# A change to a kernel

A Trainium2 kernel in Tile for eight cores. Each change is traced through the code before it is run; then its result is given, and at the end why.

## The inputs

From the reference program:

~~~python
D_MODEL = 1024
BATCH = 1
SEQ = 2048
DEPTH = 1
PLE_DIM = 256
D_MIX_SSD = D_MODEL
D_MIX_CONV = D_MODEL
D_MIX = D_MIX_SSD + D_MIX_CONV
SSD_HEAD_DIM = 64
SSD_HEADS = D_MIX_SSD // SSD_HEAD_DIM
SSD_GROUPS = 2
HEADS_PER_GROUP = SSD_HEADS // SSD_GROUPS
D_STATE = 64
SSD_CONV_W = 4
CHUNK = 128
SSD_CONV_DIM = D_MIX_SSD + 2 * SSD_GROUPS * D_STATE
SC_CONV_W = 3
IN_SPLITS = [SSD_CONV_DIM, SSD_HEADS, D_MIX_SSD, D_MIX_CONV, D_MIX_CONV, D_MIX_CONV, D_MIX_CONV]
IN_COLS = sum(IN_SPLITS)
EPS = 1e-6
kernel_name = "hybrid_ssd_shortconv_parallel_heads"
_drawn_inputs = setup_float32
def setup_float32(seed: int = 0) -> dict:
    key = jax.random.key(0)
    ks = jax.random.split(key, 16)
    f32 = jnp.float32
    x = jax.random.normal(ks[0], (BATCH, SEQ, D_MODEL), f32)
    p = jax.random.normal(ks[1], (DEPTH, BATCH, SEQ, PLE_DIM), f32)
    norm_pre = 1.0 + 0.05 * jax.random.normal(ks[2], (DEPTH, D_MODEL), f32)
    norm_post = 1.0 + 0.05 * jax.random.normal(ks[3], (DEPTH, D_MODEL), f32)
    w_in = jax.random.normal(ks[4], (DEPTH, D_MODEL, IN_COLS), f32) * D_MODEL ** -0.5
    ssd_conv_w = jax.random.normal(ks[5], (DEPTH, SSD_CONV_W, SSD_CONV_DIM), f32) * SSD_CONV_W ** -0.5
    ssd_conv_b = 0.02 * jax.random.normal(ks[6], (DEPTH, SSD_CONV_DIM), f32)
    dt0 = jnp.exp(jax.random.uniform(ks[7], (DEPTH, SSD_HEADS), f32,
                                     math.log(1e-3), math.log(1e-1)))
    dt_bias = dt0 + jnp.log(-jnp.expm1(-dt0))
    a_log = jnp.log(jax.random.uniform(ks[8], (DEPTH, SSD_HEADS), f32, 1.0, 16.0))
    d_skip = 1.0 + 0.05 * jax.random.normal(ks[9], (DEPTH, SSD_HEADS), f32)
    ssd_norm = 1.0 + 0.05 * jax.random.normal(ks[10], (DEPTH, D_MIX_SSD), f32)
    sc_conv_w = jax.random.normal(ks[11], (DEPTH, SC_CONV_W, D_MIX_CONV), f32) * SC_CONV_W ** -0.5
    w_out = jax.random.normal(ks[12], (DEPTH, D_MIX, D_MODEL), f32) * D_MIX ** -0.5
    w_ple_gate = jax.random.normal(ks[13], (DEPTH, D_MODEL, D_MODEL), f32) * D_MODEL ** -0.5
    w_ple_proj = jax.random.normal(ks[14], (DEPTH, PLE_DIM, D_MODEL), f32) * (0.5 * PLE_DIM ** -0.5)
    return {"x": x, "p": p, "norm_pre": norm_pre, "norm_post": norm_post, "w_in": w_in,
            "ssd_conv_w": ssd_conv_w, "ssd_conv_b": ssd_conv_b, "dt_bias": dt_bias,
            "a_log": a_log, "d_skip": d_skip, "ssd_norm": ssd_norm, "sc_conv_w": sc_conv_w,
            "w_out": w_out, "w_ple_gate": w_ple_gate, "w_ple_proj": w_ple_proj}
def setup_float32(seed=0):
    import zlib
    import numpy as np
    out = dict(_drawn_inputs(seed))
    spreads = {}
    factors = {'ssd_conv_b': 3.442}
    for name, (base, spread) in spreads.items():
        noise = np.random.default_rng([zlib.crc32(name.encode()), seed]).standard_normal(out[name].shape)
        drawn = base * np.exp(spread * noise) if base else spread * noise
        out[name] = __import__('jax').numpy.asarray(drawn.astype(out[name].dtype))
    for name, factor in factors.items():
        out[name] = (out[name] * factor).astype(out[name].dtype)
    return out
def setup_inputs():
    return {k: jnp.asarray(v).astype(jnp.bfloat16) for k, v in setup_float32(0).items()}
~~~

## The kernel

This version passes the check below.

~~~python
import numpy as np
import concourse.bass as bass
import concourse.tile as tile
from concourse import mybir
_CORES = 8
BF = mybir.dt.bfloat16
F32 = mybir.dt.float32
ACTF = mybir.ActivationFunctionType
ALU = mybir.AluOpType
L = 256
HALO = 4
LX = L + HALO
D = 1024
KT = D // 128
EPS = 1e-6
C_XS, C_B, C_C, C_DT, C_Z, C_H, C_SB, C_SC, C_ZS = 0, 1024, 1152, 1280, 1296, 2320, 3344, 4368, 5392
def input_shard_spec():
    eight = ("core_a", "core_b", "hbm")
    return {"p": (None, None, eight, None)}
def kernel(tc: tile.TileContext, ins: dict, outs: list) -> None:
    nc = tc.nc
    V, A, G, PE, SP = nc.vector, nc.scalar, nc.gpsimd, nc.tensor, nc.sync
    groups = [list(range(_CORES))]
    out = outs[0]
    x_in = ins["x"][0]
    p_in = ins["p"][0, 0]
    w_in = ins["w_in"][0].rearrange("(k p) c -> p k c", p=128)
    w_out = ins["w_out"][0].rearrange("(k p) c -> p k c", p=128)
    w_gate = ins["w_ple_gate"][0].rearrange("(k p) c -> p k c", p=128)
    w_proj = ins["w_ple_proj"][0].rearrange("(k p) c -> p k c", p=128)
    sel = np.zeros((48, 16, 128), np.float32)
    sel2 = np.zeros((48, 8, 128), np.float32)
    for h in range(16):
        for base in (0, 32):
            sel[base + h, h, :] = 1.0
            sel2[base + h, h % 8, 64 * (h // 8):64 * (h // 8) + 64] = 1.0
    import ml_dtypes
    bf = ml_dtypes.bfloat16
    sel_d = nc.inline_tensor(np.concatenate([sel.reshape(48, -1), sel2.reshape(48, -1)], 1).astype(bf), name="selc")
    tri = (np.arange(128)[None, :] >= np.arange(128)[:, None]).astype(np.float32)
    cb_np = np.concatenate([tri, np.eye(128, dtype=np.float32), np.full((128, 128), 1.0 / 512, np.float32)], 1)
    cbf_d = nc.inline_tensor(cb_np.astype(bf), name="cbfc")
    cf_np = np.concatenate([np.eye(128, dtype=np.float32), np.ones((128, 128), np.float32),
                            np.tile(np.array([[0.] + [1.] * 7 + [-0.5]], np.float32), (128, 1))], 1)
    cf_d = nc.inline_tensor(cf_np, name="cf32c")
    pid_sp = nc.sync.partition_id()
    pid_v = nc.vector.partition_id()
    from contextlib import ExitStack
    with ExitStack() as es:
        pool = es.enter_context(tc.sbuf_pool(name="main", bufs=1))
        wpool = es.enter_context(tc.sbuf_pool(name="wst", bufs=8))
        work = es.enter_context(tc.sbuf_pool(name="work", bufs=3))
        pj = es.enter_context(tc.psum_pool(name="pj", bufs=4))
        tp = es.enter_context(tc.psum_pool(name="tp", bufs=2))
        sp = es.enter_context(tc.psum_pool(name="sp", bufs=2))
        xt = pool.tile([128, 2, D], BF, name="xt")
        xh = pool.tile([HALO, D], BF, name="xh")
        SP.dma_start(out=xt[:], in_=x_in[bass.ds(pid_sp * L, L), :].rearrange("(c p) d -> p c d", p=128))
        SP.dma_start(out=xh[:], in_=x_in[bass.ds((pid_sp * L + (2048 - HALO)) % 2048, HALO), :])
        cbf = pool.tile([128, 384], BF, name="cbf")
        cf = pool.tile([128, 265], F32, name="cf")
        G.dma_start(out=cbf[:], in_=cbf_d[:, :])
        G.dma_start(out=cf[:], in_=cf_d[:, :])
        triu, identb, ones512 = cbf[:, 0:128], cbf[:, 128:256], cbf[:, 256:384]
        identf, onesf, hmask, nhalf = cf[:, 0:128], cf[:, 128:256], cf[:, 256:264], cf[:, 264:265]
        praw = pool.tile([128, 128], BF, name="praw")
        V.memset(praw[:], 0.0)
        rowv = lambda name, k: ins[name][0].rearrange("(t p) -> t p", p=128) if k == 1 else ins[name][0].rearrange("k (t p) -> (k t) p", p=128)
        G.dma_start(out=praw[0:40, :], in_=ins["ssd_conv_w"][0].rearrange("k (t p) -> (k t) p", p=128))
        G.dma_start(out=praw[40:50, :], in_=rowv("ssd_conv_b", 1))
        G.dma_start(out=praw[50:58, :], in_=rowv("norm_pre", 1))
        G.dma_start(out=praw[58:66, :], in_=rowv("ssd_norm", 1))
        G.dma_start(out=praw[66:90, :], in_=ins["sc_conv_w"][0].rearrange("k (t p) -> (k t) p", p=128))
        dsk = pool.tile([128, 2], BF, name="dsk")
        G.dma_start(out=dsk[96:104, :], in_=ins["d_skip"][0].rearrange("(t q) -> t q", q=2))
        hb = pool.tile([16, 2], BF, name="hb")
        G.dma_start(out=hb[:, 0:1], in_=ins["dt_bias"][0].rearrange("(h o) -> h o", o=1))
        G.dma_start(out=hb[:, 1:2], in_=ins["a_log"][0].rearrange("(h o) -> h o", o=1))
        selt = pool.tile([48, 24, 128], BF, name="selt")
        G.dma_start(out=selt[:], in_=sel_d[:, :].rearrange("k (h m) -> k h m", m=128))
        pt = pool.tile([128, 2, 256], BF, name="pt")
        def wload(c0, n, name):
            t = wpool.tile([128, KT, 512], BF, name=name, tag="w")
            SP.dma_start(out=t[:, :, 0:n], in_=w_in[:, :, c0:c0 + n])
            return t
        wB = wload(C_B, 272, "wB")
        wxs = [wload(C_XS + 512 * i, 512, "wxs") for i in range(2)]
        G.dma_start(out=pt[:], in_=p_in.rearrange("(c p) d -> p c d", p=128))
        npost = pool.tile([128, D], BF, name="npost")
        G.dma_start(out=npost[:], in_=ins["norm_post"][0:1, :].partition_broadcast(128) if False else ins["norm_post"][0].partition_broadcast(128))
        V.tensor_copy(out=praw[96:104, :].rearrange("t (q j) -> t q j", q=2),
                      in_=dsk[96:104, :].unsqueeze(2).to_broadcast([8, 2, 64]))
        pp_ps = tp.tile([128, 128], BF, name="pp_ps", tag="tp")
        PE.transpose(out=pp_ps[:], in_=praw[:], identity=identb)
        par = pool.tile([128, 128], F32, name="par")
        V.tensor_copy(out=par[:], in_=pp_ps[:])
        cw = lambda k, t: par[:, k * 10 + t:k * 10 + t + 1]
        cbias = lambda t: par[:, 40 + t:41 + t]
        ssn = lambda t: par[:, 58 + t:59 + t]
        scw = lambda k, t: par[:, 66 + k * 8 + t:67 + k * 8 + t]
        dskp = lambda t: par[:, 96 + t:97 + t]
        xnT = pool.tile([128, KT, LX], BF, name="xnT")
        junk = pool.tile([128, D], BF, name="junk")
        st = pool.tile([128, 16], F32, name="st")
        xn = pool.tile([128, 2, D], BF, name="xn", tag="xn")
        xhn = pool.tile([HALO, D], BF, name="xhn")
        def rstd_of(dst, src, n):
            V.tensor_scalar(out=dst, in0=src, scalar1=1.0 / n, scalar2=EPS, op0=ALU.mult, op1=ALU.add)
            G.tensor_tensor(out=dst, in0=dst, in1=nhalf[0:dst.shape[0], :], op=ALU.pow)
        npre_b = par[:, 50:58]
        A.activation(out=junk[0:HALO, :], in_=xh[:], func=ACTF.Square, accum_out=st[0:HALO, 2:3])
        rstd_of(st[0:HALO, 5:6], st[0:HALO, 2:3], D)
        V.tensor_scalar(out=xhn[:], in0=xh[:], scalar1=st[0:HALO, 5:6], scalar2=hmask[0:HALO, bass.ds(pid_v, 1)], op0=ALU.mult, op1=ALU.mult)
        for c in range(2):
            A.activation(out=junk[:], in_=xt[:, c, :], func=ACTF.Square, accum_out=st[:, c:c + 1])
            rstd_of(st[:, 3 + c:4 + c], st[:, c:c + 1], D)
            V.tensor_scalar(out=xn[:, c, :], in0=xt[:, c, :], scalar1=st[:, 3 + c:4 + c], scalar2=None, op0=ALU.mult)
            ps = tp.tile([128, KT, 128], BF, name="xT_ps", tag="tp")
            for k in range(KT):
                PE.transpose(out=ps[:, k, :], in_=xn[:, c, k * 128:(k + 1) * 128], identity=identb)
            V.tensor_tensor(out=xnT[:, :, HALO + c * 128:HALO + (c + 1) * 128], in0=ps[:],
                            in1=npre_b.unsqueeze(2).to_broadcast([128, KT, 128]), op=ALU.mult)
        psh = tp.tile([128, KT, HALO], BF, name="xh_ps", tag="tp")
        for k in range(KT):
            PE.transpose(out=psh[:, k, :], in_=xhn[:, k * 128:(k + 1) * 128], identity=identb[0:HALO, 0:HALO])
        V.tensor_tensor(out=xnT[:, :, 0:HALO], in0=psh[:], in1=npre_b.unsqueeze(2).to_broadcast([128, KT, HALO]), op=ALU.mult)
        def proj(w, co, m, halo=True, name="pj"):
            ps = pj.tile([128, 512], F32, name=name, tag="pj")
            n0 = 0 if halo else HALO
            for k in range(KT):
                PE.matmul(out=ps[0:m, n0:LX], lhsT=w[:, k, co:co + m], rhs=xnT[:, k, n0:LX], start=(k == 0), stop=(k == KT - 1))
            return ps
        dtp = proj(wB, 256, 16, halo=False, name="dt_ps")
        TR = pool.tile([80, L], F32, name="TR")
        V.memset(TR[:], 0.0)
        hbf = pool.tile([16, 4], F32, name="hbf")
        V.tensor_copy(out=hbf[:, 0:2], in_=hb[:])
        A.activation(out=TR[0:16, :], in_=dtp[0:16, HALO:LX], func=ACTF.Softplus, bias=hbf[:, 0:1])
        A.activation(out=hbf[:, 2:3], in_=hbf[:, 1:2], func=ACTF.Exp)
        adt = pool.tile([16, L], F32, name="adt")
        V.tensor_scalar(out=adt[:], in0=TR[0:16, :], scalar1=hbf[:, 2:3], scalar2=-1.0, op0=ALU.mult, op1=ALU.mult)
        cs = pool.tile([16, L], F32, name="cs")
        ds = pool.tile([16, L], F32, name="ds")
        for c in range(2):
            sl = slice(c * 128, (c + 1) * 128)
            V.tensor_tensor_scan(out=cs[:, sl], data0=onesf[0:16, :], data1=adt[:, sl], initial=0.0, op0=ALU.mult, op1=ALU.add)
            A.activation(out=ds[:, sl], in_=cs[:, sl], func=ACTF.Exp, scale=-1.0, bias=cs[:, c * 128 + 127:c * 128 + 128])
        cs2 = pool.tile([48, L], BF, name="cs2")
        V.memset(cs2[:], 0.0)
        V.tensor_copy(out=cs2[0:16, :], in_=cs[:])
        V.tensor_tensor(out=cs2[32:48, :], in0=cs[:], in1=cs2[0:16, :], op=ALU.subtract)
        V.tensor_tensor(out=TR[32:48, :], in0=ds[:], in1=TR[0:16, :], op=ALU.mult)
        V.tensor_copy(out=TR[64:80, :], in_=cs[:])
        TS = pool.tile([128, 2, 80], F32, name="TS")
        tsp = sp.tile([128, 2, 80], F32, name="tsp", tag="sp")
        for c in range(2):
            PE.transpose(out=tsp[:, c, :], in_=TR[:, c * 128:(c + 1) * 128], identity=identf[0:80, 0:80])
        V.tensor_copy(out=TS[:], in_=tsp[:])
        diff = pool.tile([128, 2, 16, 128], F32, name="diff", tag="d16")
        E = pool.tile([128, 2, 16, 128], BF, name="E")
        for hp in range(8):
            ps = sp.tile([128, 2, L], F32, name="cs_ps", tag="sp")
            for q in range(2):
                PE.matmul(out=ps[:, q, :], lhsT=selt[:, 2 * hp + q, :], rhs=cs2[:], start=True, stop=True)
            for q in range(2):
                for c in range(2):
                    h = 2 * hp + q
                    V.tensor_scalar(out=diff[:, c, h, :], in0=ps[:, q, c * 128:(c + 1) * 128],
                                    scalar1=TS[:, c, 64 + h:65 + h], scalar2=0.0, op0=ALU.subtract, op1=ALU.min)
        for c in range(2):
            A.activation(out=E[:, c], in_=diff[:, c], func=ACTF.Exp)
        ecs = pool.tile([128, 8, L], BF, name="ecs")
        Dt = pool.tile([128, 2, 8], F32, name="Dt")
        for jp in range(4):
            ps = sp.tile([128, 2, L], F32, name="ecs_ps", tag="sp")
            for q in range(2):
                PE.matmul(out=ps[:, q, :], lhsT=selt[:, 16 + 2 * jp + q, :], rhs=cs2[:], start=True, stop=True)
            A.activation(out=ecs[:, 2 * jp:2 * jp + 2, :], in_=ps[:], func=ACTF.Exp)
            A.activation(out=Dt[:, :, 2 * jp:2 * jp + 2], in_=ps[:].rearrange("p q (c l) -> p c q l", c=2)[:, :, :, 127], func=ACTF.Exp)
        xsT = pool.tile([128, 8, L], BF, name="xsT")
        BT = pool.tile([128, L], BF, name="BT")
        CT = pool.tile([128, L], BF, name="CT")
        def conv_silu(ps, t, dst):
            acc = work.tile([128, L], F32, name="cacc", tag="f1")
            A.activation(out=acc[:], in_=ps[:, HALO:LX], func=ACTF.Copy, scale=cw(3, t))
            for k in (2, 1, 0):
                sh = 3 - k
                V.scalar_tensor_tensor(out=acc[:], in0=ps[:, HALO - sh:LX - sh], scalar=cw(k, t), in1=acc[:], op0=ALU.mult, op1=ALU.add)
            A.activation(out=dst, in_=acc[:], func=ACTF.Silu, bias=cbias(t))
        conv_silu(proj(wB, 0, 128), 8, BT[:])
        conv_silu(proj(wB, 128, 128), 9, CT[:])
        for t in range(8):
            conv_silu(proj(wxs[t // 4], (t % 4) * 128, 128), t, xsT[:, t, :])
        cbm = pool.tile([128, 2, 2, 128], BF, name="cbm")
        for g in range(2):
            ps = sp.tile([128, 2, 128], F32, name="cb_ps", tag="sp")
            for c in range(2):
                sl = slice(c * 128, (c + 1) * 128)
                PE.matmul(out=ps[:, c, :], lhsT=BT[64 * g:64 * g + 64, sl], rhs=CT[64 * g:64 * g + 64, sl], start=True, stop=True)
            V.tensor_tensor(out=cbm[:, g], in0=ps[:], in1=triu.unsqueeze(1).to_broadcast([128, 2, 128]), op=ALU.mult)
        Bs = pool.tile([128, 2, 128], BF, name="Bs")
        bps = tp.tile([128, 2, 128], BF, name="b_ps", tag="tp")
        for c in range(2):
            PE.transpose(out=bps[:, c, :], in_=BT[:, c * 128:(c + 1) * 128], identity=identb)
        V.tensor_copy(out=Bs[:], in_=bps[:])
        xd = pool.tile([128, 2, 16, 64], BF, name="xd", tag="xd")
        xdd = pool.tile([128, 2, 16, 64], BF, name="xdd", tag="xdd")
        S = []
        for c in range(2):
            ps = tp.tile([128, 16, 64], BF, name="xs_ps", tag="tp")
            for t in range(8):
                PE.transpose(out=ps[:, 2 * t:2 * t + 2, :].rearrange("p q j -> p (q j)"), in_=xsT[:, t, c * 128:(c + 1) * 128], identity=identb)
            V.tensor_tensor(out=xdd[:, c], in0=ps[:], in1=TS[:, c, 32:48].unsqueeze(2).to_broadcast([128, 16, 64]), op=ALU.mult)
            V.tensor_tensor(out=xd[:, c], in0=ps[:], in1=TS[:, c, 0:16].unsqueeze(2).to_broadcast([128, 16, 64]), op=ALU.mult)
            sps = sp.tile([128, 8, 64], F32, name="st_ps", tag="sp")
            for g in range(2):
                PE.matmul(out=sps[64 * g:64 * g + 64], lhsT=Bs[:, c, 64 * g:64 * g + 64], rhs=xdd[:, c, 8 * g:8 * g + 8, :], start=True, stop=True)
            S.append(sps)
        S0 = pool.tile([128, 8, 64], F32, name="S0")
        A.activation(out=S0[:], in_=S[0][:], func=ACTF.Copy)
        snd = pool.tile([128, 528], BF, name="snd")
        s1 = pool.tile([128, 8, 64], F32, name="s1")
        V.tensor_tensor(out=s1[:], in0=S0[:], in1=Dt[:, 1].unsqueeze(2).to_broadcast([128, 8, 64]), op=ALU.mult)
        V.tensor_tensor(out=snd[:, 0:512].rearrange("p (j q) -> p j q", j=8), in0=s1[:], in1=S[1][:], op=ALU.add)
        V.tensor_tensor(out=snd[:, 512:528].bitcast(F32), in0=Dt[:, 0], in1=Dt[:, 1], op=ALU.mult)
        R = pool.tile([128, _CORES, 528], BF, name="R")
        with tc.collective(replica_groups=groups, shared_outs=[R[:]], sems=1) as cc:
            (recv,) = cc.sems
            inc = cc.remote_dma_broadcast_einops(R[:], snd[:], remote_sem=recv, repeat="R p f -> S p R f")
            cc.wait_inc(recv, inc, acquire=[R[:]])
        zs = pool.tile([128, 8, L], BF, name="zs")
        for i in range(2):
            w = wload(C_Z + 512 * i, 512, "wz")
            for q in range(4):
                ps = proj(w, q * 128, 128, halo=False)
                A.activation(out=zs[:, 4 * i + q, :], in_=ps[:, HALO:LX], func=ACTF.Silu)
        for c in range(2):
            for g in range(2):
                V.tensor_tensor(out=E[:, c, 8 * g:8 * g + 8, :], in0=E[:, c, 8 * g:8 * g + 8, :],
                                in1=cbm[:, g, c, :].unsqueeze(1).to_broadcast([128, 8, 128]), op=ALU.mult)
        V.tensor_tensor(out=ecs[:], in0=ecs[:], in1=CT[:].unsqueeze(1).to_broadcast([128, 8, L]), op=ALU.mult)
        epst = pool.tile([128, 1], F32, name="epst")
        V.memset(epst[:], EPS)
        ymix = pool.tile([128, 16, L], BF, name="ymix")
        def sc_tiles(i):
            wh = wload(C_H + 512 * i, 512, "wh")
            wc = wload(C_SC + 512 * i, 512, "wc")
            wb = wload(C_SB + 512 * i, 512, "wb")
            wz = wload(C_ZS + 512 * i, 512, "wzs")
            for q in range(4):
                t = 4 * i + q
                hps = proj(wh, q * 128, 128)
                hs = work.tile([128, LX], BF, name="hs", tag="hs")
                A.activation(out=hs[:], in_=hps[:, 0:LX], func=ACTF.Copy)
                cps = proj(wc, q * 128, 128)
                u = work.tile([128, LX], BF, name="u", tag="u")
                V.tensor_tensor(out=u[:], in0=cps[:, 0:LX], in1=hs[:], op=ALU.mult)
                va = work.tile([128, L], F32, name="va", tag="f1")
                A.activation(out=va[:], in_=u[:, HALO:LX], func=ACTF.Copy, scale=scw(2, t))
                for k in (1, 0):
                    sh = 2 - k
                    V.scalar_tensor_tensor(out=va[:], in0=u[:, HALO - sh:LX - sh], scalar=scw(k, t), in1=va[:], op0=ALU.mult, op1=ALU.add)
                bps_ = proj(wb, q * 128, 128, halo=False)
                vb = work.tile([128, L], BF, name="vb", tag="vb")
                V.tensor_tensor(out=vb[:], in0=bps_[:, HALO:LX], in1=va[:], op=ALU.mult)
                zps = proj(wz, q * 128, 128, halo=False)
                zz = work.tile([128, L], BF, name="zz", tag="zz")
                A.activation(out=zz[:], in_=zps[:, HALO:LX], func=ACTF.Silu)
                V.tensor_tensor(out=ymix[:, 8 + t, :], in0=vb[:], in1=zz[:], op=ALU.mult)
        sc_tiles(0)
        wp = pool.tile([128, 2, D], BF, name="wp")
        sc_tiles(1)
        SP.dma_start(out=wp[:], in_=w_proj)
        def wload4(src, i, name):
            t = wpool.tile([128, 4, D], BF, name=name, tag="w")
            SP.dma_start(out=t[:], in_=src[:, 4 * i:4 * i + 4, :])
            return t
        wo = [wload4(w_out, i, "wo") for i in range(4)]
        wg = [wload4(w_gate, i, "wg") for i in range(2)]
        Pall = pool.tile([128, _CORES, 8, 64], F32, name="Pall", tag="d16")
        V.memset(Pall[:, 0], 0.0)
        Rs = lambda r: R[:, r, 0:512].rearrange("p (j q) -> p j q", j=8)
        V.tensor_copy(out=Pall[:, 1], in_=Rs(0))
        for r in range(1, 7):
            V.tensor_tensor(out=Pall[:, r + 1], in0=Pall[:, r], in1=R[:, r, 512:528].bitcast(F32).unsqueeze(2).to_broadcast([128, 8, 64]), op=ALU.mult)
            V.tensor_tensor(out=Pall[:, r + 1], in0=Pall[:, r + 1], in1=Rs(r), op=ALU.add)
        prev = pool.tile([128, 2, 8, 64], BF, name="prev")
        pf = pool.tile([128, 8, 64], F32, name="pf")
        V.tensor_copy(out=pf[:], in_=Pall[:, bass.ds(pid_v, 1)].rearrange("p o j q -> p (o j) q"))
        V.tensor_copy(out=prev[:, 0], in_=pf[:])
        V.tensor_tensor(out=pf[:], in0=pf[:], in1=Dt[:, 0].unsqueeze(2).to_broadcast([128, 8, 64]), op=ALU.mult)
        V.tensor_tensor(out=prev[:, 1], in0=pf[:], in1=S0[:], op=ALU.add)
        yz = pool.tile([128, 8, L], BF, name="yz", tag="xdd")
        sq = pool.tile([128, 8, L], BF, name="sq", tag="xn")
        for b in range(4):
            ps = sp.tile([128, 2, L], F32, name="y_ps", tag="sp")
            for tt in range(2):
                for q in range(2):
                    h = 2 * (2 * b + tt) + q
                    for c in range(2):
                        PE.matmul(out=ps[64 * q:64 * q + 64, tt, c * 128:(c + 1) * 128], lhsT=xd[:, c, h, :], rhs=E[:, c, h, :],
                                  start=(tt == 0 and c == 0), stop=False, skip_group_check=True)
            for tt in range(2):
                for q in range(2):
                    h = 2 * (2 * b + tt) + q
                    g, j = h // 8, h % 8
                    for c in range(2):
                        PE.matmul(out=ps[64 * q:64 * q + 64, tt, c * 128:(c + 1) * 128], lhsT=prev[64 * g:64 * g + 64, c, j, :],
                                  rhs=ecs[64 * g:64 * g + 64, j, c * 128:(c + 1) * 128], start=False, stop=True, skip_group_check=True)
            for tt in range(2):
                t = 2 * b + tt
                yt = work.tile([128, L], F32, name="yt", tag="f1")
                V.scalar_tensor_tensor(out=yt[:], in0=xsT[:, t, :], scalar=dskp(t), in1=ps[:, tt, :], op0=ALU.mult, op1=ALU.add)
                V.tensor_tensor(out=yz[:, t, :], in0=yt[:], in1=zs[:, t, :], op=ALU.mult)
                A.activation(out=sq[:, t, :], in_=yz[:, t, :], func=ACTF.Square)
        rs = pool.tile([128, 2, L], F32, name="rs")
        ssp = sp.tile([128, 2, L], F32, name="ss_ps", tag="sp")
        for g in range(2):
            for i in range(4):
                PE.matmul(out=ssp[:, g, :], lhsT=ones512, rhs=sq[:, 4 * g + i, :], start=(i == 0), stop=(i == 3))
        A.preload_act_table_set("natural_log_exp_and_others")
        A.activation(out=rs[:], in_=ssp[:], func=ACTF.Ln, bias=epst[:])
        A.activation(out=rs[:], in_=rs[:], func=ACTF.Exp, scale=-0.5)
        for g in range(2):
            for i in range(4):
                t = 4 * g + i
                V.scalar_tensor_tensor(out=ymix[:, t, :], in0=yz[:, t, :], scalar=ssn(t), in1=rs[:, g, :], op0=ALU.mult, op1=ALU.mult)
        pT = pool.tile([128, 2, L], BF, name="pT")
        pps = tp.tile([128, 2, L], BF, name="pT_ps", tag="tp")
        for c in range(2):
            for k in range(2):
                PE.transpose(out=pps[:, k, c * 128:(c + 1) * 128], in_=pt[:, c, k * 128:(k + 1) * 128], identity=identb)
        V.tensor_copy(out=pT[:], in_=pps[:])
        ple = pool.tile([128, 2, D], BF, name="ple")
        for c in range(2):
            for n in range(2):
                ps = pj.tile([128, 512], F32, name="ple_ps", tag="pj")
                for k in range(2):
                    PE.matmul(out=ps[:], lhsT=pT[:, k, c * 128:(c + 1) * 128], rhs=wp[:, k, n * 512:(n + 1) * 512], start=(k == 0), stop=(k == 1))
                A.activation(out=ple[:, c, n * 512:(n + 1) * 512], in_=ps[:], func=ACTF.Copy, scale=0.5)
        x2 = pool.tile([128, 2, D], BF, name="x2", tag="xd")
        x2T = pool.tile([128, 2, KT, 128], BF, name="x2T")
        st2 = pool.tile([128, 2, 4], F32, name="st2")
        for c in range(2):
            mp = []
            for n in range(2):
                ps = pj.tile([128, 512], F32, name="mix_ps", tag="pj")
                for k in range(16):
                    PE.matmul(out=ps[:], lhsT=ymix[:, k, c * 128:(c + 1) * 128], rhs=wo[k // 4][:, k % 4, n * 512:(n + 1) * 512], start=(k == 0), stop=(k == 15))
                A.activation(out=junk[:, n * 512:(n + 1) * 512], in_=ps[:], func=ACTF.Square, accum_out=st2[:, c, n:n + 1])
                mp.append(ps)
            V.tensor_tensor(out=st2[:, c, 2:3], in0=st2[:, c, 0:1], in1=st2[:, c, 1:2], op=ALU.add)
            rstd_of(st2[:, c, 3:4], st2[:, c, 2:3], D)
            for n in range(2):
                sl = slice(n * 512, (n + 1) * 512)
                t1 = work.tile([128, 512], F32, name="t1", tag="t1", bufs=2)
                V.scalar_tensor_tensor(out=t1[:], in0=mp[n][:], scalar=st2[:, c, 3:4], in1=npost[:, sl], op0=ALU.mult, op1=ALU.mult)
                V.tensor_tensor(out=x2[:, c, sl], in0=t1[:], in1=xt[:, c, sl], op=ALU.add)
            ps = tp.tile([128, KT, 128], BF, name="x2T_ps", tag="tp")
            for k in range(KT):
                PE.transpose(out=ps[:, k, :], in_=x2[:, c, k * 128:(k + 1) * 128], identity=identb)
            V.tensor_copy(out=x2T[:, c], in_=ps[:])
        every = [[wpool.tile([128, _CORES, 512], BF, name=f"ev{c}{n}", tag="w") for n in range(2)] for c in range(2)]
        with tc.collective(replica_groups=groups, shared_outs=[every[c][n][:] for c in range(2) for n in range(2)], sems=4) as cc:
            for c in range(2):
                for n in range(2):
                    sl = slice(n * 512, (n + 1) * 512)
                    ps = pj.tile([128, 512], F32, name="g_ps", tag="pj")
                    for k in range(KT):
                        PE.matmul(out=ps[:], lhsT=x2T[:, c, k, :], rhs=wg[k // 4][:, k % 4, sl], start=(k == 0), stop=(k == KT - 1))
                    th = work.tile([128, 512], BF, name="th", tag="th", bufs=2)
                    A.activation(out=th[:], in_=ps[:], func=ACTF.Tanh, scale=0.5)
                    o1 = work.tile([128, 512], BF, name="o1", tag="o1", bufs=2)
                    V.scalar_tensor_tensor(out=o1[:], in0=th[:], scalar=1.0, in1=ple[:, c, sl], op0=ALU.add, op1=ALU.mult)
                    ot = work.tile([128, 512], BF, name="ot", tag="ot", bufs=4)
                    V.tensor_tensor(out=ot[:], in0=o1[:], in1=x2[:, c, sl], op=ALU.add)
                    sem = cc.sems[2 * c + n]
                    inc = cc.remote_dma_broadcast_einops(every[c][n][:], ot[:], remote_sem=sem, repeat="R p f -> S p R f")
                    cc.wait_inc(sem, inc, acquire=[every[c][n][:]])
        ov = out[0].rearrange("(r c p) d -> c p r d", c=2, p=128)
        for c in range(2):
            for n in range(2):
                SP.dma_start(out=ov[c, :, :, n * 512:(n + 1) * 512], in_=every[c][n][:])
~~~

## The check

Each version is built for the chip and then run in the instruction-level simulator with its race detector on. The run must end, and the outputs must be finite and agree with the reference within bounds. A version can fail by a data race, a semaphore race, a deadlock, NaN or inf, wrong values, a read of memory that it has not written, or a refusal by the build. The simulator fills memory that was never written with NaN and refuses most reads of bytes that still belong to an earlier tile. Tile gives a tile its slot at its first write; tiles of one tag take their slots in the order in which the code first writes them, while other ready work may be reordered; a deadlock over slots is found when the kernel is built.

## Change 1, to the kernel above

~~~diff
--- before.py
+++ after.py
@@ -2,6 +2,7 @@
 import concourse.bass as bass
 import concourse.tile as tile
 from concourse import mybir
+from concourse.libnrt import PhysicalAddress, get_fabric, logical_to_physical_core_id
 _CORES = 8
 BF = mybir.dt.bfloat16
 F32 = mybir.dt.float32
@@ -59,16 +60,16 @@
         SP.dma_start(out=xh[:], in_=x_in[bass.ds((pid_sp * L + (2048 - HALO)) % 2048, HALO), :])
         cbf = pool.tile([128, 384], BF, name="cbf")
         cf = pool.tile([128, 265], F32, name="cf")
-        G.dma_start(out=cbf[:], in_=cbf_d[:, :])
-        G.dma_start(out=cf[:], in_=cf_d[:, :])
+        A.dma_start(out=cbf[:], in_=cbf_d[:, :])
         triu, identb, ones512 = cbf[:, 0:128], cbf[:, 128:256], cbf[:, 256:384]
         identf, onesf, hmask, nhalf = cf[:, 0:128], cf[:, 128:256], cf[:, 256:264], cf[:, 264:265]
         praw = pool.tile([128, 128], BF, name="praw")
-        V.memset(praw[:], 0.0)
+        V.memset(praw[64:128, :], 0.0)
         rowv = lambda name, k: ins[name][0].rearrange("(t p) -> t p", p=128) if k == 1 else ins[name][0].rearrange("k (t p) -> (k t) p", p=128)
-        G.dma_start(out=praw[0:40, :], in_=ins["ssd_conv_w"][0].rearrange("k (t p) -> (k t) p", p=128))
-        G.dma_start(out=praw[40:50, :], in_=rowv("ssd_conv_b", 1))
-        G.dma_start(out=praw[50:58, :], in_=rowv("norm_pre", 1))
+        A.dma_start(out=praw[50:58, :], in_=rowv("norm_pre", 1))
+        G.dma_start(out=cf[:], in_=cf_d[:, :])
+        A.dma_start(out=praw[0:40, :], in_=ins["ssd_conv_w"][0].rearrange("k (t p) -> (k t) p", p=128))
+        A.dma_start(out=praw[40:50, :], in_=rowv("ssd_conv_b", 1))
         G.dma_start(out=praw[58:66, :], in_=rowv("ssd_norm", 1))
         G.dma_start(out=praw[66:90, :], in_=ins["sc_conv_w"][0].rearrange("k (t p) -> (k t) p", p=128))
         dsk = pool.tile([128, 2], BF, name="dsk")
@@ -77,7 +78,7 @@
         G.dma_start(out=hb[:, 0:1], in_=ins["dt_bias"][0].rearrange("(h o) -> h o", o=1))
         G.dma_start(out=hb[:, 1:2], in_=ins["a_log"][0].rearrange("(h o) -> h o", o=1))
         selt = pool.tile([48, 24, 128], BF, name="selt")
-        G.dma_start(out=selt[:], in_=sel_d[:, :].rearrange("k (h m) -> k h m", m=128))
+        A.dma_start(out=selt[:], in_=sel_d[:, :].rearrange("k (h m) -> k h m", m=128))
         pt = pool.tile([128, 2, 256], BF, name="pt")
         def wload(c0, n, name):
             t = wpool.tile([128, KT, 512], BF, name=name, tag="w")
@@ -112,14 +113,21 @@
         rstd_of(st[0:HALO, 5:6], st[0:HALO, 2:3], D)
         V.tensor_scalar(out=xhn[:], in0=xh[:], scalar1=st[0:HALO, 5:6], scalar2=hmask[0:HALO, bass.ds(pid_v, 1)], op0=ALU.mult, op1=ALU.mult)
         for c in range(2):
-            A.activation(out=junk[:], in_=xt[:, c, :], func=ACTF.Square, accum_out=st[:, c:c + 1])
+            if c == 0:
+                A.activation(out=junk[:], in_=xt[:, c, :], func=ACTF.Square, accum_out=st[:, c:c + 1])
+            else:
+                V.scalar_tensor_tensor(out=xn[:, c, :], in0=xt[:, c, :], scalar=1.0, in1=xt[:, c, :], op0=ALU.mult, op1=ALU.mult, accum_out=st[:, c:c + 1])
             rstd_of(st[:, 3 + c:4 + c], st[:, c:c + 1], D)
             V.tensor_scalar(out=xn[:, c, :], in0=xt[:, c, :], scalar1=st[:, 3 + c:4 + c], scalar2=None, op0=ALU.mult)
             ps = tp.tile([128, KT, 128], BF, name="xT_ps", tag="tp")
             for k in range(KT):
                 PE.transpose(out=ps[:, k, :], in_=xn[:, c, k * 128:(k + 1) * 128], identity=identb)
-            V.tensor_tensor(out=xnT[:, :, HALO + c * 128:HALO + (c + 1) * 128], in0=ps[:],
-                            in1=npre_b.unsqueeze(2).to_broadcast([128, KT, 128]), op=ALU.mult)
+            if c == 0:
+                V.tensor_tensor(out=xnT[:, :, HALO + c * 128:HALO + (c + 1) * 128], in0=ps[:],
+                                in1=npre_b.unsqueeze(2).to_broadcast([128, KT, 128]), op=ALU.mult)
+            else:
+                for k in range(KT):
+                    A.activation(out=xnT[:, k, HALO + 128:HALO + 256], in_=ps[:, k, :], func=ACTF.Copy, scale=npre_b[:, k:k + 1])
         psh = tp.tile([128, KT, HALO], BF, name="xh_ps", tag="tp")
         for k in range(KT):
             PE.transpose(out=psh[:, k, :], in_=xhn[:, k * 128:(k + 1) * 128], identity=identb[0:HALO, 0:HALO])
@@ -360,7 +368,8 @@
             for k in range(KT):
                 PE.transpose(out=ps[:, k, :], in_=x2[:, c, k * 128:(k + 1) * 128], identity=identb)
             V.tensor_copy(out=x2T[:, c], in_=ps[:])
-        every = [[wpool.tile([128, _CORES, 512], BF, name=f"ev{c}{n}", tag="w") for n in range(2)] for c in range(2)]
+        every = [[wpool.tile([128, _CORES - 1, 512], BF, name=f"ev{c}{n}", tag="w") for n in range(2)] for c in range(2)]
+        ov = out[0].rearrange("(r c p) d -> c p r d", c=2, p=128)
         with tc.collective(replica_groups=groups, shared_outs=[every[c][n][:] for c in range(2) for n in range(2)], sems=4) as cc:
             for c in range(2):
                 for n in range(2):
@@ -374,10 +383,16 @@
                     V.scalar_tensor_tensor(out=o1[:], in0=th[:], scalar=1.0, in1=ple[:, c, sl], op0=ALU.add, op1=ALU.mult)
                     ot = work.tile([128, 512], BF, name="ot", tag="ot", bufs=4)
                     V.tensor_tensor(out=ot[:], in0=o1[:], in1=x2[:, c, sl], op=ALU.add)
-                    sem = cc.sems[2 * c + n]
-                    inc = cc.remote_dma_broadcast_einops(every[c][n][:], ot[:], remote_sem=sem, repeat="R p f -> S p R f")
-                    cc.wait_inc(sem, inc, acquire=[every[c][n][:]])
-        ov = out[0].rearrange("(r c p) d -> c p r d", c=2, p=128)
-        for c in range(2):
-            for n in range(2):
-                SP.dma_start(out=ov[c, :, :, n * 512:(n + 1) * 512], in_=every[c][n][:])
+                    SP.dma_start(out=ov[c, :, 0, sl], in_=ot[:])
+                    ev, sem = every[c][n], cc.sems[2 * c + n]
+                    for arm in tc.SwitchCoreId(engines=[mybir.EngineType.Pool], n=128):
+                        r = arm.logical % _CORES
+                        at = [PhysicalAddress.from_phys(logical_to_physical_core_id(arm.logical - r + q)) for q in range(_CORES)]
+                        root = at[0]
+                        mask = lambda q: get_fabric().get_dma_mask(at[q].rid, int(at[q].se_id), root.rid, int(root.se_id))
+                        if r == 0:
+                            cc.wait_entry_barrier(synchronizes=[ev[:]])
+                            cc.wait_inc(sem, sum(mask(q).bit_count() for q in range(1, _CORES)), acquire=[ev[:]])
+                        else:
+                            cc.remote_dma(ev[:, r - 1, :], ot[:], remote_sem=sem, pid=root.pnc, routing_id=root.rid, dma_engine_mask=mask(r))
+                    SP.dma_start(out=ov[c, :, 1:, sl], in_=ev[:])
~~~

### Trace

1. The hunks, in the diff's order.
   - An import of `PhysicalAddress`, `get_fabric` and `logical_to_physical_core_id`.
   - The loads of `cbf`, `selt` and three `praw` row ranges move to the A queue. The load of `cf` stays on G, but later. `V.memset` covers only `praw[64:128, :]`.
   - For chunk 1, the square sum moves to `V.scalar_tensor_tensor` writing `xn[:, 1, :]` and `st[:, 1:2]`. The evacuation of `xT_ps` becomes eight `A.activation` copies with a per-partition scale.
   - `every` shrinks to `[128, 7, 512]` under tag "w", and `ov` moves up.
   - The four broadcasts become a gather: a direct store of `ot`, a `tc.SwitchCoreId` on Pool with `wait_entry_barrier` and `wait_inc` in one arm and `remote_dma` in the others, then a store of `ev`. It uses `cc.sems[0..3]`.

2. Does any `praw` row stay unwritten before `PE.transpose(out=pp_ps[:], in_=praw[:], ...)`? The DMAs fill 0:40, 40:50, 50:58, 58:66 and 66:90. The memset fills 64:128, so rows 90 to 95 and 104 to 127 are zero. Rows 96 to 103 then receive the `dsk` copy. The union is 0 to 127. Rows 64 to 89 are written twice, but the memset is traced first and Tile orders a write after a write. Closed.

3. Do the new queues change what is legal? `cbf`, `selt` and the `praw` rows are plain BF to BF copies without a cast. The Trainium skill's DMA page ties only cast and accumulate to GpSimd, and allows plain loads from ACT. `cf` is first used by `rstd_of` and `hmask`, after its load in program order. The dependence on the tile carries a semaphore, whichever queue loads it.

4. Is the chunk 1 square sum sound? It reads `xt[:, 1, :]` twice, both SBUF inputs starting at partition 0. It writes the squares into `xn[:, 1, :]` and the sum into F32 `st[:, 1:2]`. Then `rstd_of` reads `st[:, 1:2]` and writes `st[:, 4:5]`. The next `V.tensor_scalar` overwrites `xn[:, 1, :]` before the transposes read it. The accumulator is 4 bytes wide; its combining operation is not visible in the printed lines.

5. Are the eight ACT copies legal? `ps` is 8 × 128 × 2 = 2048 bytes, one bank. ACT may read bf16 from PSUM at an aligned address, and the output lies in SBUF. For k = 0, column `par[:, 50:51]` scales `xnT[:, 0, 132:260]`; for k = 3, column 53; for k = 7, column 57 scales k-tile 7. These are the columns and ranges of the old broadcast multiply. All eight transposes precede the reads, and Tile separates engines within a bank. Closed.

6. Do sizes and offsets of the gather agree? `ev` takes 7 × 512 × 2 = 7168 bytes in a slot of 8192. Core r = 1 sends to `ev[:, 0, :]`, r = 4 to `ev[:, 3, :]`, r = 7 to `ev[:, 6, :]`. The root stores its own `ot` at `ov[c, :, 0, sl]` and seven rows at `ov[c, :, 1:, sl]`. Row r - 1 lands at index r, so the root's result has the right layout.

7. Can the waits be met by the wrong increments? There are four sems, one per pair (c, n), each used once. The root waits for `sum(mask(q).bit_count() for q in range(1, _CORES))`. Sender r passes `dma_engine_mask=mask(r)`, computed by the same function with the same arguments. If each engine in the mask adds one, sum and arrivals match. The lambda is called inside its own arm, so late binding of `at` and `root` does no harm. How `remote_dma` behaves before the entry barrier is in unseen lines.

8. Is `ot` released too early? It has `bufs=4` and four trips, so no slot is reused. Both readers, the SP store and the Pool send, read without writing.

9. Who writes `ev` on a core with r ≠ 0? Before the change, each core's broadcast landed in `every[c][n]` on every core, and each core waited before storing. Now every send names `pid=root.pnc`, so all seven land in the root's SBUF. On core 3, the Pool arm only runs `cc.remote_dma(...)`, whose destination is on core 0. There is no local write and no wait. Yet `SP.dma_start(out=ov[c, :, 1:, sl], in_=ev[:])` stands outside the switch and runs on all eight cores.

10. What does that SP read meet? Counting tag "w" from 0: `wB` 0, `wxs` 1-2, `wz` 3-4, the first `sc_tiles` 5-8, the second 9-12, `wo` 13-16, `wg` 17-18, `ev` 19-22. With eight slots taken in order, `ev00` follows index 11 (`wb`), `ev01` follows 12 (`wzs`), and `ev10` and `ev11` follow 13 and 14 (`wo`). On a non-root core, those bytes were last written by weight loads and belong to earlier tiles. `shared_outs` declares the tiles, but no printed line fills them there.

11. Could this read be harmless? Even unchecked, a non-root core stores its own `ot` at index 0 of `ov` and old weights at 1 to 7. Only a check confined to the root's output, with no refusal of stale bytes on other cores, would let it through. The printed check states that most reads of bytes that still belong to an earlier tile are refused, and names no exception for a core.

12. Weighing. The early hunks close, and the root's gather is consistent in shapes and counts. The remaining fault is the SP read of `ev` on seven cores, met on every schedule at the first (c, n). Wrong values on the non-root outputs would come only after it. The forecast is a refused read of another tile's data. The doubt is whether collective ownership through `shared_outs` counts those bytes as claimed, and whether only the root's output is compared.

Verdict before the run: it reads memory that it has not written, or goes out of bounds (chance of passing: 42 in 100).

### Result

The version read memory that it had not written, or went out of bounds.

~~~text
concourse.bass_interp.WorkerFailure: Worker process crashed during simulation: 2 (exit code 1), 3 (exit code 1), 5 (exit code 1), 6 (exit code 1), 7 (exit code 1)
Worker 2 raised RuntimeError: Attempt to read data for sbuf tensor ev00_1329 (id: 140) accessed memory that's potentially conflicting with
- wb_835 (line 84, id: 89)
(The other workers' errors are in this exception's `raised`, and on stderr.)
~~~

## Why change 1 failed

Another version passed the same check. Against the failing version:

~~~diff
--- before.py
+++ after.py
@@ -385,7 +385,7 @@
                     V.tensor_tensor(out=ot[:], in0=o1[:], in1=x2[:, c, sl], op=ALU.add)
                     SP.dma_start(out=ov[c, :, 0, sl], in_=ot[:])
                     ev, sem = every[c][n], cc.sems[2 * c + n]
-                    for arm in tc.SwitchCoreId(engines=[mybir.EngineType.Pool], n=128):
+                    for arm in tc.SwitchCoreId(engines=[mybir.EngineType.Pool, mybir.EngineType.SP], n=128):
                         r = arm.logical % _CORES
                         at = [PhysicalAddress.from_phys(logical_to_physical_core_id(arm.logical - r + q)) for q in range(_CORES)]
                         root = at[0]
@@ -393,6 +393,6 @@
                         if r == 0:
                             cc.wait_entry_barrier(synchronizes=[ev[:]])
                             cc.wait_inc(sem, sum(mask(q).bit_count() for q in range(1, _CORES)), acquire=[ev[:]])
+                            SP.dma_start(out=ov[c, :, 1:, sl], in_=ev[:])
                         else:
                             cc.remote_dma(ev[:, r - 1, :], ot[:], remote_sem=sem, pid=root.pnc, routing_id=root.rid, dma_engine_mask=mask(r))
-                    SP.dma_start(out=ov[c, :, 1:, sl], in_=ev[:])
~~~

The switch sends every transfer to one place: `cc.remote_dma(ev[:, r - 1, :], ot[:], remote_sem=sem, pid=root.pnc, ...)`. Only the core with `r == 0` receives data in `ev` and declares a wait for it. `SP.dma_start(out=ov[c, :, 1:, sl], in_=ev[:])` stands after the switch, so all eight cores run it. On a core with `r != 0`, nothing has written `ev`.

Tag "w" has eight slots. Counting from `wB` as 0, `ev00` is the 20th tile, index 19, and takes the slot of index 11, the second `wb`. The message fits that count: `ev00_1329` against `wb_835`, on worker 2. The rule that decides is the check's, and the message shows it applied: most reads of bytes that still belong to an earlier tile are refused, this one of `ev` among them.

The repair adds SP to the engines of `tc.SwitchCoreId` and moves the store into the `r == 0` arm, after `cc.wait_inc(..., acquire=[ev[:]])`. Only the core that receives then reads `ev`, so the fault is cured.

On a chip the read would not fault. Seven cores would store old weight bytes at indices 1 to 7 of `ov`, which are rows 256 to 2047 of their `out`. Whether that harms depends on whether `out` is per core and which copy counts, which the printed lines do not show.

The trace in hindsight. The forecast was right. Steps 9 and 10 decided it: no local writer of `ev` off the root, and tile index 19 following 11, `wb`, which fits the names in the message.

Step 9's "no wait" holds only inside the arm of a non-root core. A read of the acquired buffer `ev` after the join waits on every core for the largest count that any arm announced, and the join pads the other arms up to it. The store on core 3 therefore does wait, but for a padded count that brings no data, so step 9's conclusion stands. 

Steps 4 and 7 rested on unseen behaviour (the accumulator's combining operation, `remote_dma` in arms that do not call `wait_entry_barrier`); the passing version keeps both, so in the simulator neither fails. The result settles step 12's first doubt: `shared_outs` does not claim the bytes on a core that receives nothing.

To carry over. When a broadcast becomes a gather to one core, check that each later read of the receive buffer stands inside the receiving core's arm, since the other cores run the code after the switch on bytes that nobody wrote there.
